# A change to a kernel

A Trainium2 kernel in raw Bass. Each change is traced through the code before it is run; then its result is given, and at the end why.

## The inputs

From the reference program:

~~~python
D_MODEL = 1024
BATCH = 1
SEQ = 256
DEPTH = 2
N_MEM = 256
HEAD_DIM = 64
MIX_WIDTH = D_MODEL
MEM_HEADS = 4
MEM_WIDTH = MEM_HEADS * HEAD_DIM
MAIN_WIDTH = MIX_WIDTH - MEM_WIDTH
SB_HEADS = MAIN_WIDTH // HEAD_DIM
CONV_WIDTH = 3
D_FF = -(-8 * D_MODEL // (3 * 256)) * 256
N_A_LAYERS = DEPTH // 2
N_B_LAYERS = DEPTH - N_A_LAYERS
BLOCK_Q = 128
EPS = 1e-6
DEPTH_2 = 1
GRID_W = 64
CTX_LEN = 256
N_MOD = 6
SGU_WIDTH = 1024
SGU_CHUNK = 128
SGU_GROUPS = 8
SGU_GROUP_DIM = SGU_WIDTH // SGU_GROUPS
GLA_HEADS = 4
GLA_KEY_DIM = D_MODEL // 2
GLA_VAL_DIM = D_MODEL
GLA_HEAD_K = GLA_KEY_DIM // GLA_HEADS
GLA_HEAD_V = GLA_VAL_DIM // GLA_HEADS
GLA_RANK = 16
GLA_GATE_NORMALIZER = 16.0
GLA_CHUNK = 64
D_FF_2 = 2816
CONV_K = 3
IN_SPLITS = (SGU_WIDTH, SGU_WIDTH, GLA_KEY_DIM, GLA_VAL_DIM, D_MODEL, D_MODEL, GLA_KEY_DIM, GLA_VAL_DIM, 2 * GLA_RANK)
D_IN = sum(IN_SPLITS)
OFF_KVG = sum(IN_SPLITS[:6])
_drawn_inputs = setup_inputs
def setup_inputs(seed=0):
    out = dict(first_inputs(seed))
    for name, value in second_inputs(seed + 1).items():
        if name != "x":
            out[name + "_2"] = value
    return out
def setup_inputs(seed=0):
    import zlib
    import numpy as np
    out = dict(_drawn_inputs(seed))
    spreads = {}
    factors = {'kv_norm': 17.176,
     'ffn_norm': 3.302,
     'mem_norm': 8.0,
     'final_norm': 2.761,
     'ctx_2': 3.027,
     'c_ctx_2': 4.365,
     'b_ada_2': 5.273,
     'sgu_ln_g_2': 26.73,
     'sgu_ln_b_2': 200.0,
     'sgu_b_2': 13.506,
     'gla_w2_2': 3.039,
     'gla_b2_2': 8.0,
     'gla_norm_g_2': 15.176,
     'ffn_conv_b_2': 64.0,
     'norm2_g_2': 5.302}
    for name, (base, spread) in spreads.items():
        noise = np.random.default_rng([zlib.crc32(name.encode()), seed]).standard_normal(out[name].shape)
        drawn = base * np.exp(spread * noise) if base else spread * noise
        out[name] = __import__('jax').numpy.asarray(drawn.astype(out[name].dtype))
    for name, factor in factors.items():
        out[name] = (out[name] * factor).astype(out[name].dtype)
    return out
~~~

## The kernel

This version passes the check below. Parts that the changes do not touch are left out, as marked.

~~~python
from contextlib import ExitStack
from itertools import chain
import numpy as np
import concourse.bass as bass
from concourse import mybir
P = 128
D = 1024
KC = D // P
T = 256
TT = T // P
FF = 2816
FC = FF // P
# ... lines 13 to 17 left out
NMOD = 48
# ... lines 19 to 21 left out
ROWS, COLS = 4, 64
# ... lines 23 to 31 left out
AX = mybir.AxisListType.X
FFN_SLOTS = 3 * FC
STAGES = [("mem_k0", 2), ("mem_v0", 2), ("a_q", 2), ("a_c", MC), ("a_u", MC), ("a_b", MC), ("w_o0", KC),
# ... lines 35 to 38 left out
          ("r", KC), ("ga", KC), ("gb", KC), ("br_a", KC), ("br_b", KC), ("w_o2", KC), ("ffn2", FFN_SLOTS)]
# ... lines 40 to 54 left out
for _n in range(N_SLOTS):
    LOADS.append(("slot", _n))
    LOADS += [("mod", _a) for _a in MODS_AFTER.get(_n, ())]
# ... lines 58 to 66 left out
def gate_slot(l, j):
    return AT[f"ffn{l}"] + (2 * j if j < 2 else 4 + 3 * (j - 2))
def up_slot(l, j):
    return gate_slot(l, j) + 1
def down_slot(l, j):
    return gate_slot(l, j + 2) + 2 if j + 2 < FC else AT[f"ffn{l}"] + FFN_SLOTS - (FC - j)
VEC_PARTS = [("mem_norm", 8), ("mix0", 8), ("mix1", 8), ("kv", 8), ("ffn0", 8), ("ffn1", 8), ("final", 8),
             ("norm1", 8), ("norm2", 8), ("final2", 8), ("conv", 3 * MC), ("b_ada", NMOD),
             ("gla_b2", 2 * GH), ("gla_g", 8), ("sgu_g", 8), ("sgu_b", 8), ("fconv", 9 * FC), ("fconv_b", FC), ("halves", 2)]
VEC_AT, VEC_N = {}, 0
for _name, _n in VEC_PARTS:
    VEC_AT[_name] = VEC_N
    VEC_N += _n
CHAINS = {
    "inverse_rms": ("quartered", "rs_ln", "rs_square", "rs"),
# ... lines 82 to 87 stand in the diff
    "decay_dve": ("decay_min", "decay", "scan", "decay_left", "kd"),
    "scores_dve": ("sc", "sc_sum"),
    "vs_dve": ("vs_stats", "vs_var", "vs_unit"),
    "x_added": ("x_add_even", "x_add"),
    "conv_dve": ("conv1", "conv2"),
    "zeroed": ("init", "cu_zero", "img_zero"),
    "modulation": ("mod_dot", "mod"),
    "spatial_dve": ("sg_bias", "sg_scaled", "sg_gated", "sg_lo"),
}
SEMAPHORE = {name: chain for chain, names in CHAINS.items() for name in names}
class Signals:
# ... lines 99 to 106 left out
    def mark(self, name, *index, by=1):
        sem = SEMAPHORE.get(name, name)
        self.count[sem] = self.count.get(sem, 0) + by
        assert (name, *index) not in self.value, (name, index)
        self.value[(name, *index)] = self.count[sem]
        return self.sem(name), by
    def past(self, name, *index):
        return self.sem(name), self.table[(name, *index)] if self.table else 1
class Pace:
    def __init__(self):
        self.at = 1
    def to(self, step):
        while self.at < step:
            self.at += 1
# ... lines 121 to 141 left out
def norm_low(tag, k):
    return ("norm_lo_dve", tag, k)
# ... lines 144 to 146 left out
def build(nc, table, stream, vec, xT, memT, ctxT, c_rows, sq_consts, masks, scan_mask, sgu_bc, sgu_wT, gla_w2, out):
    pe, act, dve, pool, sp = nc.tensor, nc.scalar, nc.vector, nc.gpsimd, nc.sync
    with ExitStack() as ctx:
        def sb(name, shape, dt=F32):
            return ctx.enter_context(nc.sbuf_tensor(name, shape, dt))
        signals = Signals(nc, ctx, table)
        mark, past = signals.mark, signals.past
        raw = [sb(f"raw{r}", [P, D]) for r in range(RAW)]
        w_hi = [sb(f"w_hi{r}", [P, D], F32R) for r in range(RING)]
        w_lo = [sb(f"w_lo{r}", [P, D], F32R) for r in range(RING)]
        X = sb("X", [P, KC, T])
        H = (sb("H_hi", [P, KC, T], F32R), sb("H_lo", [P, KC, T], F32R))
        Y = (sb("Y_hi", [P, KC, T], F32R), sb("Y_lo", [P, KC, T], F32R))
        SQ = sb("SQ", [P, KC, T])
        RS = sb("RS", [P, 2, T])
        G = [(sb(f"G_hi{i}", [P, T], F32R), sb(f"G_lo{i}", [P, T], F32R)) for i in range(2)]
        GF = sb("GF", [P, T])
        consts = sb("consts", [P, 3 * P])
        mask_sb = sb("mask_sb", [P, 3, P], U32)
        scan_m = sb("scan_m", [P, T])
        V = sb("V", [P, VEC_N])
        MOD = sb("MOD", [P, NMOD, 2])
        GS = sb("GS", [P, 3, KC])
        CROW = sb("CROW", [P, D])
        EPS_COL = sb("EPS_COL", [P, 1])[:]
        small = sb("small", [P, 64])
        W2 = sb("W2", [P, 512])
        LR = sb("LR", [P, 2, T])
        with ExitStack() as shared:
            ARENA = shared.enter_context(nc.sbuf_tensor("ARENA", [P, 24832], F32))
# ... lines 177 to 183 stand in the diff
            v = ARENA[:, at:at + n]
            if len(shape) == 1:
                return v
            names = "abc"[:len(shape)]
            return v.rearrange(f"p ({' '.join(names)}) -> p {' '.join(names)}",
                               **{names[i]: shape[i] for i in range(1, len(shape))})
        PS = ctx.enter_context(nc.psum_tensor("PS", [P, 8, 512], F32))
        IDENT, ONES, TRI = (consts[:, k * P:(k + 1) * P] for k in range(3))
        causal = mask_sb[:, 0]
        MEM = area(0, KC, T)
# ... lines 194 to 217 left out
        CKI, CKD = KI, KD
        ST = [area(at, 2 * GH, 256) for at in (16384, 18432, 12288)]
        ST_LAST = [CROW[:, k * 256:(k + 1) * 256] for k in range(GH)] + [two[:, k] for two in (LR, RS) for k in range(2)]
        SC = KD
        SCF = SC.rearrange("p d h (t c) -> p d (h t) c", t=TT)
        LA = SQ[:].rearrange("p (d h) t -> p d h t", d=2)
        KDT = SQ[:].rearrange("p c (a t) -> p (c a) t", a=2)
        RS4 = QD[:, 0]
        DEC = small[:, 32:64].rearrange("p (d h n) -> p d h n", d=2, h=GH)
        IMGS = area(0, 2, ROWS + 2, COLS + 2)
# ... lines 228 to 233 stand in the diff
            return V[:, at:at + 1]
        SH1, SC1, G1, SH2, SC2, G2 = (lambda c, b=0, k=k: MOD[:, 8 * k + c, b:b + 1] for k in range(6))
        def state(m, i):
            return ST[m][:, i] if m < GN - 1 else ST_LAST[i]
        def conv_sum(j):
            return PS[:, 2 * (j % 2), T:2 * T].rearrange("p (r c) -> p r c", r=ROWS)
        def up_product(j):
            return PS[:, 2 * (j % 2) + 1, T:2 * T]
        def in_flight(g):
            g = g % IN_FLIGHT
# ... lines 244 to 254 left out
        def sync_program():
# ... lines 256 to 258 left out
            for i, (kind, n) in enumerate(LOADS):
# ... lines 260 to 264 left out
                if (kind, n) == ("slot", 1):
                    sp.dma_start(X[:], xT).then_inc(*mark("x_in", by=16))
# ... lines 267 to 279 left out
        def pe_program():
# ... lines 281 to 295 left out
            def tall(o, h, ready=None, within=None, order=range(KC)):
                nonlocal n
                r = slot()
                for k in order:
                    if ready:
                        pe.wait_ge(*past(*ready[k]))
                    if within and k == KC - 2:
                        within()
                    w = slice(k * P, (k + 1) * P)
                    last = mm3(o, w_hi[r][:, w], w_lo[r][:, w], h[0][:, k], h[1][:, k], k == order[0], k == order[-1])
                last.then_inc(*mark("used", n))
                n += 1
            def wide(outs, h, width, part):
# ... lines 309 to 319 left out
                last.then_inc(*mark("used", n))
                n += 1
            def project(stage, count, h, release, side=None, ready=None, steps=1, order=range(KC)):
                assert n == AT[stage], (stage, n)
                for i in range(count):
                    b = bank_of(n)
                    claim(b)
                    tall(PS[:, b, 0:T], h, ready if i == 0 else None, order=order)
                    emptied[b] = [release(i)]
                    if side:
                        side.step(steps)
# ... lines 331 to 357 left out
            def residual_sum(l):
                claim(4)
                pe.wait_ge(*past("sq_sum", l, KC - 1))
                mm(PS[:, 4, 0:T], ONES, SQ[:, 0]).then_inc(*mark("sum", f"res{l}"))
                emptied[4] = [("rs", f"res{l}")]
# ... lines 363 to 412 left out
            def down(l, j):
# ... lines 414 to 423 left out
                last.then_inc(*mark("used", n))
# ... lines 425 to 629 left out
            def launch_norms():
# ... lines 631 to 637 left out
                pe.wait_ge(*past("rs", "mem0"))
# ... lines 639 to 664 left out
            project("mem_k1", 2, Y, lambda i: ("km", 1, i), side, [norm_low("mem1", k) for k in range(KC)])
            project_tokens("mem_v1", 256, Y, (0, 1), ("vm", 1), side)
            project("b_qm", 2, H, lambda i: ("qm", 1, i), None, [norm_low("mix1", k) for k in range(KC)])
# ... lines 668 to 670 left out
            kv_ready = [norm_low("kv", k) for k in range(KC)]
            for i in range(MC):
                b = bank_of(n)
                claim(b)
                tall(PS[:, b, 0:T], Y, kv_ready if i == 0 else None)
# ... lines 676 to 680 left out
            project("ctx_lr", 1, CX, lambda i: ("lr", 0), side, [norm_low("ctx", k) for k in range(KC)])
# ... lines 682 to 692 left out
            project("lr", 1, H2, lambda i: ("lr", 1), side, [norm_low("norm1", k) for k in range(KC)])
            project("k", GH, H2, lambda i: ("kb", 1, i), side)
            project("q", GH, H2, lambda i: ("qb", i), side)
            project_tokens("v0", 512, H2, (0, 1), ("vb", 1, 0), side)
            project_tokens("v1", 512, H2, (2, 3), ("vb", 1, 1), side)
            side.finish()
            side = Side(linear_attention())
            project("u", KC, H2, lambda i: ("u", i), side)
            project_tokens("vs0", 512, H2, (0, 1), ("vsb", 0), side)
            project_tokens("vs1", 512, H2, (2, 3), ("vsb", 1), side)
            project("r", KC, H2, lambda i: ("r", i), side)
            project("ga", KC, H2, lambda i: ("ga", i), side)
            project("gb", KC, H2, lambda i: ("gb", i), side)
            project("br_a", KC, Y2, lambda i: ("br_a", i), side, [("sg_lo", c // 2) for c in range(KC)])
# ... lines 707 to 723 stand in the diff
                down(2, j - 2)
            down(2, FC - 2)
            down(2, FC - 1)
            assert n == N_SLOTS
            sum_squares("out")
        def act_program():
            n = 0
            def exp_set():
                act.preload_act_table_set("natural_log_exp_and_others")
            def fill():
# ... lines 734 to 736 left out
                at = raw_of("slot", n)
                act.wait_ge(*past(f"loaded{at}", "slot", n))
                if n >= RING:
                    act.wait_ge(*past("used", n - RING))
                act.activation(w_hi[n % RING][:], raw[at][:], ACT.Copy).then_inc(*mark("hi", n))
                n += 1
            def squares(tag, src, ready, at=SQ):
                for c in range(0, KC, 2):
                    if ready:
                        act.wait_ge(*past(*ready[c // 2]))
                    act.activation(at[:, c:c + 2], src[:, c:c + 2], ACT.Square).then_inc(*mark("sq", tag, c // 2))
            def power(tag, dst, src, scale, ready):
                act.wait_ge(*past(*ready))
                act.activation(dst, src, ACT.Ln, bias=EPS_COL, scale=scale).then_inc(*mark("rs_ln", tag))
                act.wait_ge(*past("rs_ln", tag))
                act.activation(dst, dst, ACT.Exp, scale=-0.5).then_inc(*mark("rs", tag))
            def copy_quarters(tag, b=4):
                act.wait_ge(*past("quarters", tag))
                act.activation(RS_OF[tag], PS[:, b, 0:T], ACT.Copy).then_inc(*mark("quartered", tag))
            def inverse_rms(tag, b=4):
                if tag in RS_OF:
                    power(tag, RS_OF[tag], PS[:, b, 0:T], 1.0 / (32 * D), ("sum", tag))
                else:
                    power(tag, RS[:, 0], PS[:, b, 0:T], 1.0 / D, ("sum", tag))
            def norm_his(tag, dst, shift=None, via=SQ):
                for c in range(KC + 1):
                    if c:
                        k = c - 1
                        act.wait_ge(*past("norm", tag, k))
                        if shift is None:
                            act.activation(dst[0][:, k], via[:, k], ACT.Copy).then_inc(*mark("norm_hi", tag, k))
                        else:
                            act.activation(dst[0][:, k], via[:, k], ACT.Identity,
                                           bias=shift(k)).then_inc(*mark("norm_hi", tag, k))
                    yield
            def whole(task, fills=0):
                left = KC + 1 - fills
                while True:
                    left -= 1
                    if fills and -fills <= left < 0:
                        fill()
                    if next(task, "end") == "end":
                        return
# ... lines 780 to 782 left out
            def project(stage, count, evac, side=None, steps=1, then=None):
                for i in range(count):
                    evac(i, AT[stage] + i)
                    if then and i == count - 1:
                        then(i)
                    fill()
                    if then and i != count - 1:
                        then(i)
                    if side:
                        side.step(steps)
            def copied(dst, name, *index):
                def evac(i, s):
                    act.wait_ge(*past("used", s))
                    act.activation(dst[:, i], PS[:, bank_of(s), 0:T], ACT.Copy).then_inc(*mark(name, *index, i))
                return evac
            def keep_lr(s):
                def evac(i, at):
                    act.wait_ge(*past("used", at))
                    act.activation(LR[:, s], PS[:, bank_of(at), 0:T], ACT.Copy).then_inc(*mark("lr", s))
                return evac
            def left(i, s):
                pass
            def project_tokens(stage, width, dst, banks, name, index, side, steps=1):
                parts = KC * width // D
                for part in range(parts):
                    if part == parts - 1:
                        act.wait_ge(*past("used", AT[stage] + part))
                        act.activation(dst, PS[:, banks[0]:banks[1] + 1, 0:width],
                                       ACT.Copy).then_inc(*mark(name, *index))
                    fill()
                    side.step(steps)
            def memory_attention(l):
# ... lines 815 to 826 left out
                for h in range(MEMH):
# ... lines 828 to 830 left out
                    act.activation(PT[:, h], PS[:, bs[h]], ACT.Copy).then_inc(*mark("ma_pt", l, h))
                for c in range(2):
                    yield from pace.to(10 + l + c)
                    act.wait_ge(*past("ma_out", l, c))
                    act.activation(Y_MEM[l][0][:, MC + c], PS[:, 4 + c, 0:T],
                                   ACT.Copy).then_inc(*mark("ma_hi", l, c))
                yield from pace.to(12 + l)
            def residual_square(l, into=None, g=None):
                def then(i):
                    act.wait_ge(*past("added", l, i))
                    act.activation(SQ[:, i], X[:, i], ACT.Square).then_inc(*mark("res_sq", l, i))
                    if into is not None:
                        act.activation(into[0][:, i], X[:, i], ACT.Copy, scale=g(i)).then_inc(*mark("h_hi", l, i))
                return then
            def hidden(l, j):
                act.wait_ge(*past("hidden", l, j))
                if j > 1:
                    act.wait_ge(*past("used", down_slot(l, j - 2)))
                act.activation(G[j % 2][0][:], up_product(j), ACT.Copy).then_inc(*mark("g_hi", l, j))
# ... lines 850 to 853 left out
            def ffn(l, tail=None):
                for j in range(FC):
                    beside = tail if j >= FC - 6 else None
                    act.wait_ge(*past("gate", l, j))
                    act.activation(GF[:], GF[:], ACT.Silu).then_inc(*mark("silu", l, j))
# ... lines 859 to 876 left out
            def stick_group(g):
# ... lines 878 to 886 left out
                act.activation(LN[:, hs], LN[:, hs], ACT.Ln, bias=1.0).then_inc(*mark("softplus", g))
# ... lines 888 to 891 left out
            def stick_outputs():
                pace = Pace()
                for c in range(1, MC, 2):
                    yield from pace.to(14 + c)
                    act.wait_ge(*past("so", c))
                    act.activation(H[0][:, c - 1:c + 1], PS[:, 2 + c // 2].rearrange("p (c t) -> p c t", c=2),
                                   ACT.Copy).then_inc(*mark("so_hi", c // 2))
# ... lines 899 to 907 left out
            def block1_end():
# ... lines 909 to 912 left out
                act.activation(RS[:, 0], PS[:, 4, 0:T], ACT.Copy).then_inc(*mark("quartered", "final"))
# ... lines 914 to 918 left out
                act.activation(RS[:, 1], LR[:, 1], ACT.Exp, scale=-1.0).then_inc(*mark("rs_square", "final"))
                act.activation(RS[:, 0], LR[:, 1], ACT.Exp, scale=-0.5).then_inc(*mark("rs", "final"))
# ... lines 921 to 924 left out
                act.activation(RS[:, 1], RS[:, 1], ACT.Exp, scale=-0.5).then_inc(*mark("rs", "norm1"))
                yield from pace.to(8)
                yield from norm_his("norm1", H2, lambda c: SH1(c))
            def log_decays(s, tmp, pace):
                for d in range(2):
                    yield from pace.to(2 + d)
                    act.wait_ge(*past("decay_z", s, d))
                    for hh in range(GH):
                        act.activation(tmp[:, d, hh], PS[:, 4 + 2 * d + hh // 2, (hh % 2) * T:(hh % 2 + 1) * T],
                                       ACT.Abs, bias=gain("gla_b2", d * GH + hh)).then_inc(*mark("decay_abs", s, d, hh))
# ... lines 935 to 937 left out
                    act.activation(tmp[:, d], tmp[:, d], ACT.Ln, bias=1.0).then_inc(*mark("decay_ln", s, d))
# ... lines 939 to 941 left out
            def transposed_kd(s, pace, steps):
                for d in range(2):
                    yield from pace.to(steps[d])
                    act.wait_ge(*past("kd_turned", s, d))
                    act.activation(KDT[:, 8 * d:8 * d + 8],
                                   PS[:, 4 + 2 * d:6 + 2 * d].rearrange("p b (i t) -> p (b i) t", i=4),
                                   ACT.Copy).then_inc(*mark("kdt", s, d))
            def context_states():
# ... lines 950 to 955 left out
                for i in range(2):
                    yield from pace.to(16 + i)
                    act.wait_ge(*past("ctx_state", i))
                    act.activation(ST[0][:, 4 * i:4 * i + 4],
                                   PS[:, 4 + 2 * i:6 + 2 * i].rearrange("p b (i v) -> p (b i) v", i=2),
                                   ACT.Copy).then_inc(*mark("st0", i))
# ... lines 962 to 973 left out
            def spatial_high(c):
                act.wait_ge(*past("sg_gated", c // 2))
                act.activation(Y2[0][:, c - 1:c + 1], UB[:, c - 1:c + 1], ACT.Copy).then_inc(*mark("sg_hi", c // 2))
# ... lines 977 to 1021 left out
            def ob_split(hh):
                act.wait_ge(*past("ob", hh))
                act.activation(H2[0][:, 2 * hh:2 * hh + 2], SQ[:, 2 * hh:2 * hh + 2],
                               ACT.Copy).then_inc(*mark("ob_hi", hh))
            exp_set()
            act.wait_ge(*past("vec_in"))
            for half in range(2):
                act.wait_ge(*past(f"mem_half{half}"))
                for k in range(4 * half, 4 * half + 4):
                    act.activation(Y[0][:, k], MEM[:, k], ACT.Copy,
                                   scale=gain("mem_norm", k)).then_inc(*mark("norm_hi", "mem0", k))
# ... lines 1033 to 1048 left out
            act.wait_ge(*past("used", AT["mem_v0"] + 1))
# ... lines 1050 to 1054 left out
            def conv_first(i):
                act.wait_ge(*past("cu", i))
                act.activation(CV[:, i], CU[:, i, 0:T], ACT.Copy,
                               scale=gain("conv", i)).then_inc(*mark("conv0", i))
            def gated_hi(i):
                act.wait_ge(*past("gated", i))
                act.activation(Y[0][:, i], CV[:, i], ACT.Copy).then_inc(*mark("gated_hi", i))
# ... lines 1062 to 1073 left out
            def mix1_norm():
# ... lines 1075 to 1078 left out
                yield from norm_his("mix1", H)
# ... lines 1080 to 1082 left out
            side = Side(norm_his("kv", Y))
# ... lines 1084 to 1102 left out
            project("w_o1", KC, left, then=residual_square(1, H2, lambda c: gain("ffn1", c)))
# ... lines 1104 to 1118 left out
            side.finish()
            side = Side(linear_attention())
            project("u", KC, copied(UB, "u"), side)
            project_tokens("vs0", 512, VSB[:, :, 0:512], (0, 1), "vsb", (0,), side)
            project_tokens("vs1", 512, VSB[:, :, 512:1024], (2, 3), "vsb", (1,), side)
            project("r", KC, copied(RB, "r"), side)
            project("ga", KC, copied(GA, "ga"), side)
            project("gb", KC, copied(GB, "gb"), side)
            project("br_a", KC, left, side)
            side.finish()
            def merged_hi(i):
# ... lines 1130 to 1148 stand in the diff
                act.activation(GF[:], PS[:, 2 * (j % 2), T:2 * T], ACT.Gelu).then_inc(*mark("gelu", j))
            for j in range(FC):
                conv_gate(j)
                if j:
                    conv_value(j - 1)
                fill()
                fill()
                if j:
                    hidden(2, j - 1)
                if j > 1:
                    fill()
            conv_value(FC - 1)
            fill()
            hidden(2, FC - 1)
            fill()
            exp_set()
            squares("out", X, [("x_add", 2, c) for c in range(KC // 2)])
            copy_quarters("out")
            inverse_rms("out")
        def dve_program():
            n = 0
            def fill():
                nonlocal n
                if n < N_SLOTS and lo_by(n) == "lo_dve":
                    dve.wait_ge(*past("hi", n))
                    dve.tensor_tensor(w_lo[n % RING][:], raw[raw_of("slot", n)][:], w_hi[n % RING][:],
                                      ALU.subtract).then_inc(*mark("lo_dve", n))
# ... lines 1176 to 1178 left out
            def modulation(a):
                at = raw_of("mod", a)
                dve.wait_ge(*past(f"loaded{at}", "mod", a))
# ... lines 1182 to 1184 left out
                if a < CTX_MODS:
                    if a:
                        dve.wait_ge(*past("mod_dot", a - 1, 1))
                    dve.scalar_tensor_tensor(SQ[:, 0:4].rearrange("p c t -> p (c t)"), raw[at][:], 1.0, CTX_ROW,
                                             ALU.mult, ALU.mult,
                                             accum_out=MOD[:, a, 1:2]).then_inc(*mark("mod_dot", a, 1))
                    dve.wait_ge(*past("mod_dot", a, 1))
                dve.scalar_tensor_tensor(raw[at][:], raw[at][:], 1.0, CROW[:], ALU.mult, ALU.mult,
                                         accum_out=MOD[:, a, 0:1]).then_inc(*mark("mod_dot", a, 0))
                if a % KC == KC - 1:
                    k, both = a // KC, 2 if a < CTX_MODS else 1
                    group, at = slice(KC * k, KC * k + KC), VEC_AT["b_ada"] + KC * k
                    dve.wait_ge(*past("mod_dot", a, 0))
                    dve.tensor_tensor(MOD[:, group, 0:both], MOD[:, group, 0:both],
                                      V[:, at:at + KC].unsqueeze(2).to_broadcast([P, KC, both]),
                                      ALU.add).then_inc(*mark("mod", k))
            def norms(tag, src, g, rs, dst, shift=None, via=SQ):
                dve.wait_ge(*past("rs", rs[0]))
                for c in range(KC + 1):
                    if c < KC:
                        dve.scalar_tensor_tensor(via[:, c], src[:, c], g(c), rs[1], ALU.mult,
                                                 ALU.mult).then_inc(*mark("norm", tag, c))
                    if c:
                        k = c - 1
                        if shift is not None:
                            dve.wait_ge(*past("norm_hi", tag, k))
                            dve.scalar_tensor_tensor(dst[1][:, k], via[:, k], shift(k), dst[0][:, k], ALU.add,
                                                     ALU.subtract).then_inc(*mark("norm_lo_dve", tag, k))
                        else:
                            dve.wait_ge(*past("norm_hi", tag, k))
                            dve.tensor_tensor(dst[1][:, k], via[:, k], dst[0][:, k],
                                              ALU.subtract).then_inc(*mark("norm_lo_dve", tag, k))
                    yield
            def whole(task, fills=0):
                left = KC + 1 - fills
                while True:
                    left -= 1
                    if fills and -fills <= left < 0:
                        fill()
                    if next(task, "end") == "end":
                        return
# ... lines 1226 to 1237 left out
            def project(stage, count, evac, side=None, then=None):
                for i in range(count):
                    evac(i, AT[stage] + i)
                    if then and i == count - 1:
                        then(i)
                    fill()
                    if then and i != count - 1:
                        then(i)
                    if side:
                        side.step()
            def memory_attention(l):
# ... lines 1249 to 1269 left out
                for c in range(2):
                    yield from pace.to(10 + l + c)
                    dve.wait_ge(*past("ma_hi", l, c))
                    dve.tensor_tensor(Y_MEM[l][1][:, MC + c], PS[:, 4 + c, 0:T], Y_MEM[l][0][:, MC + c],
                                      ALU.subtract).then_inc(*mark("ma_lo", l, c))
                yield from pace.to(12 + l)
            def residual(l, scale=None):
                def evac(i, s):
                    dve.wait_ge(*past("used", s))
                    if scale is None:
                        dve.tensor_tensor(X[:, i], PS[:, bank_of(s), 0:T], X[:, i],
                                          ALU.add).then_inc(*mark("added", l, i))
                    else:
                        dve.scalar_tensor_tensor(X[:, i], PS[:, bank_of(s), 0:T], scale(i), X[:, i], ALU.mult,
                                                 ALU.add).then_inc(*mark("added", l, i))
                return evac
            def residual_low(l, into, g):
                def then(i):
                    dve.wait_ge(*past("h_hi", l, i))
                    dve.scalar_tensor_tensor(into[1][:, i], X[:, i], g(i), into[0][:, i], ALU.mult,
                                             ALU.subtract).then_inc(*mark("h_lo", l, i))
                return then
            def hidden_low(l, j):
                dve.wait_ge(*past("g_hi", l, j))
                dve.tensor_tensor(G[j % 2][1][:], up_product(j), G[j % 2][0][:],
                                  ALU.subtract).then_inc(*mark("g_lo", l, j))
            def ffn(l, tail=None):
                dve.wait_ge(*past("rs", f"res{l}"))
                for j in range(FC):
                    side = tail if j >= FC - 6 else None
                    p = j % 2
                    dve.wait_ge(*past("used", gate_slot(l, j)))
                    if j:
                        dve.wait_ge(*past("hidden", l, j - 1))
                    dve.tensor_tensor(GF[:], PS[:, 2 * p, 0:T], RS[:, 0], ALU.mult).then_inc(*mark("gate", l, j))
# ... lines 1305 to 1308 left out
                    dve.wait_ge(*past("used", up_slot(l, j)))
                    dve.wait_ge(*past("silu_rs", l, j))
                    dve.tensor_tensor(up_product(j), PS[:, 2 * p + 1, 0:T], GF[:],
                                      ALU.mult).then_inc(*mark("hidden", l, j))
# ... lines 1313 to 1326 left out
            def add_down(l, scale=None):
                dve.wait_ge(*past("used", down_slot(l, FC - 1)))
                for b in range(KC // 2):
                    two = slice(2 * b, 2 * b + 2)
                    if scale is None:
                        dve.tensor_tensor(X[:, two], PS[:, 4 + b].rearrange("p (a t) -> p a t", a=2), X[:, two],
                                          ALU.add).then_inc(*mark("x_add", l, b))
                    else:
                        dve.scalar_tensor_tensor(X[:, 2 * b], PS[:, 4 + b, 0:T], scale(2 * b), X[:, 2 * b], ALU.mult,
                                                 ALU.add).then_inc(*mark("x_add_even", l, b))
                        dve.scalar_tensor_tensor(X[:, 2 * b + 1], PS[:, 4 + b, T:2 * T], scale(2 * b + 1),
                                                 X[:, 2 * b + 1], ALU.mult,
                                                 ALU.add).then_inc(*mark("x_add", l, b))
            def stick_group(g):
# ... lines 1341 to 1350 left out
                dve.scalar_tensor_tensor(LN[:, hs], ZS[:, hs], 0.0, LN[:, hs], ALU.max,
                                         ALU.add).then_inc(*mark("minus_log_not", g))
# ... lines 1353 to 1360 left out
                dve.scalar_tensor_tensor(ZS[:, hs], PS[:, 6:8, 0:NB], -1.0, ZS[:, hs], ALU.mult,
                                         ALU.add).then_inc(*mark("log_a", g))
# ... lines 1363 to 1369 left out
            def stick_outputs():
                pace = Pace()
                for c in range(1, MC, 2):
                    yield from pace.to(14 + c)
                    dve.wait_ge(*past("so_hi", c // 2))
                    dve.tensor_tensor(H[1][:, c - 1:c + 1], PS[:, 2 + c // 2].rearrange("p (c t) -> p c t", c=2),
                                      H[0][:, c - 1:c + 1], ALU.subtract).then_inc(*mark("so_lo", c // 2))
            def scaled_gain(i, k, b, name):
                at = VEC_AT[name]
                dve.scalar_tensor_tensor(GS[:, i], MOD[:, 8 * k:8 * k + 8, b], 1.0, V[:, at:at + 8], ALU.add,
                                         ALU.mult).then_inc(*mark("gs", i))
# ... lines 1381 to 1388 left out
            def context_norm():
                dve.wait_ge(*past("mod", 1))
                scaled_gain(0, 1, 1, "norm1")
                scaled_gain(1, 1, 0, "norm1")
                dve.wait_ge(*past("gs", 1))
                f = VEC_AT["final"]
                dve.tensor_tensor(GS[:, 1], GS[:, 1], V[:, f:f + KC], ALU.mult).then_inc(*mark("gs_final"))
# ... lines 1396 to 1405 left out
            def block1_end():
# ... lines 1407 to 1411 left out
                dve.tensor_tensor(RS[:, 1], PS[:, 5, 0:T], RS[:, 1], ALU.mult).then_inc(*mark("norm_square"))
                dve.wait_ge(*past("rs", "norm1"))
                dve.tensor_tensor(RS[:, 1], RS[:, 0], RS[:, 1], ALU.mult).then_inc(*mark("rs_both"))
# ... lines 1415 to 1426 left out
            def log_decays(s, tmp, pace, steps):
# ... lines 1428 to 1435 left out
                for d in range(2):
# ... lines 1437 to 1442 left out
                    for hh in range(GH):
# ... lines 1444 to 1447 left out
                        dve.tensor_tensor_scan(dst, first, src, 0.0, ALU.mult,
                                               ALU.add).then_inc(*mark("scan", s, d, hh))
# ... lines 1450 to 1456 left out
            def context_states():
# ... lines 1458 to 1463 left out
                for c in range(KC):
                    dve.scalar_tensor_tensor(SB[:, c], PS[:, 4 + c // 4, (c % 4) * P:(c % 4 + 1) * P], gain("sgu_b", c),
                                             SB[:, c], ALU.mult, ALU.add).then_inc(*mark("sg_bias", c))
                for d in range(2):
# ... lines 1468 to 1470 left out
                    dve.tensor_tensor(CKD[:, d], LA[:, d, :, e:e + 1].to_broadcast([P, GH, T]), LA[:, d],
                                      ALU.subtract).then_inc(*mark("decay_left", 0, d))
# ... lines 1473 to 1485 left out
            def vs_units():
                mv = small[:, 24:28].rearrange("p (t a) -> p t a", t=2)
                dve.wait_ge(*past("rs", "sgu"))
# ... lines 1489 to 1491 left out
            def spatial_gated(c):
                two = slice(c - 1, c + 1)
                dve.wait_ge(*past("sg", c // 2))
                for k in range(2):
                    v = PS[:, 3, k * T:(k + 1) * T].rearrange("p (t q) -> p t q", t=TT)
                    dve.scalar_tensor_tensor(v, v, gain("sgu_g", c - 1 + k),
                                             SB[:, c - 1 + k].unsqueeze(1).to_broadcast([P, TT, P]), ALU.mult,
                                             ALU.add).then_inc(*mark("sg_scaled", c // 2, k))
# ... lines 1500 to 1503 left out
            def spatial_low(c):
                two = slice(c - 1, c + 1)
                dve.wait_ge(*past("sg_hi", c // 2))
                dve.tensor_tensor(Y2[1][:, two], UB[:, two], Y2[0][:, two],
                                  ALU.subtract).then_inc(*mark("sg_lo", c // 2))
            def states(step, half):
                for i in (2 * half, 2 * half + 1, GH + 2 * half, GH + 2 * half + 1):
# ... lines 1511 to 1516 left out
                    dve.scalar_tensor_tensor(state(step + 1, i), ST[step][:, i], DEC[:, d, hh, cn:cn + 1],
                                             PS[:, 4 + i // 2, (i % 2) * 256:(i % 2 + 1) * 256], ALU.mult,
                                             ALU.add).then_inc(*mark("st", step, i))
            def kept_decay(d):
# ... lines 1521 to 1524 left out
                dve.tensor_tensor(k4, b4[:, :, e:e + 1].to_broadcast([P, GH * GN, GCH]), b4,
                                  ALU.subtract).then_inc(*mark("decay_left", 1, d))
# ... lines 1527 to 1544 left out
            def linear_attention():
# ... lines 1546 to 1577 left out
                dve.tensor_tensor(SC[:, 0], SC[:, 0], SC[:, 1], ALU.add).then_inc(*mark("sc_sum"))
# ... lines 1579 to 1602 left out
            def ob_low(hh):
                two = slice(2 * hh, 2 * hh + 2)
                dve.wait_ge(*past("ob_hi", hh))
                dve.tensor_tensor(H2[1][:, two], SQ[:, two], H2[0][:, two],
                                  ALU.subtract).then_inc(*mark("ob_lo", hh))
            dve.memset(EPS_COL, EPS).then_inc(*mark("init", 0))
            dve.wait_ge(*past("vec_in"))
            for half in range(2):
                dve.wait_ge(*past(f"mem_half{half}"))
                for k in range(4 * half, 4 * half + 4):
                    dve.wait_ge(*past("norm_hi", "mem0", k))
                    dve.scalar_tensor_tensor(Y[1][:, k], MEM[:, k], gain("mem_norm", k), Y[0][:, k], ALU.mult,
                                             ALU.subtract).then_inc(*mark("norm_lo_dve", "mem0", k))
# ... lines 1616 to 1627 left out
            dve.wait_ge(*past("rs", "mem0"))
            for i in range(2):
                dve.wait_ge(*past("used", AT["mem_k0"] + i))
# ... lines 1631 to 1636 left out
            def conv_input(i, s):
                dve.wait_ge(*past("used", s))
# ... lines 1639 to 1641 left out
            def conv_rest(i):
                dve.wait_ge(*past("conv0", i))
                dve.scalar_tensor_tensor(CV[:, i], CU[:, i, 1:T + 1], gain("conv", MC + i), CV[:, i], ALU.mult,
                                         ALU.add).then_inc(*mark("conv1", i))
                dve.wait_ge(*past("conv1", i))
                dve.scalar_tensor_tensor(CV[:, i], CU[:, i, 2:T + 2], gain("conv", 2 * MC + i), CV[:, i], ALU.mult,
                                         ALU.add).then_inc(*mark("conv2", i))
            def gate_b(i, s):
                dve.wait_ge(*past("used", s))
                dve.wait_ge(*past("conv2", i))
                dve.tensor_tensor(CV[:, i], PS[:, bank_of(s), 0:T], CV[:, i], ALU.mult).then_inc(*mark("gated", i))
            def gated_low(i):
                dve.wait_ge(*past("gated_hi", i))
                dve.tensor_tensor(Y[1][:, i], CV[:, i], Y[0][:, i], ALU.subtract).then_inc(*mark("gated_lo", i))
# ... lines 1656 to 1659 left out
            project("a_u", MC, conv_input, side, then=conv_rest)
            project("a_b", MC, gate_b, side, then=gated_low)
            side.finish()
            project("w_o0", KC, residual(0), then=residual_low(0, H, lambda c: gain("ffn0", c)))
            ffn(0, Side(memory_norm(), context_norm()))
            add_down(0)
            side = Side(nothing(2), norms("mix1", X, lambda c: gain("mix1", c), ("mix1", RS[:, 0]), H))
# ... lines 1667 to 1681 left out
            project("w_o1", KC, residual(1), then=residual_low(1, H2, lambda c: gain("ffn1", c)))
# ... lines 1683 to 1692 left out
            def branch_a(i, s):
                dve.wait_ge(*past("used", s))
# ... lines 1695 to 1697 left out
            side.finish()
            dve.wait_ge(*past("mod", 4))
            scaled_gain(2, 4, 0, "norm2")
            def branch_b(i, s):
                dve.wait_ge(*past("used", s))
                dve.wait_ge(*past("sig_b"))
                dve.tensor_tensor(GB[:, i], PS[:, bank_of(s), 0:T], GB[:, i], ALU.mult).then_inc(*mark("br_b", i))
                dve.wait_ge(*past("br_b", i))
                dve.tensor_tensor(GB[:, i], GA[:, i], GB[:, i], ALU.add).then_inc(*mark("merged", i))
            def merged_low(i):
# ... lines 1708 to 1717 stand in the diff
                    r0, c0 = t // 3, t % 3
                    if m:
                        dve.wait_ge(*past("taps", j, m - 1))
                    dve.scalar_tensor_tensor(conv_sum(j), IMGS[:, j % 2, r0:r0 + ROWS, c0:c0 + COLS],
                                             gain("fconv", j + t * FC), conv_sum(j), ALU.mult,
# ... lines 1723 to 1736 stand in the diff
                if j > 1:
                    fill()
            conv_value(FC - 1)
            fill()
            hidden_low(2, FC - 1)
            fill()
            dve.wait_ge(*past("mod", 5))
            add_down(2, lambda c: G2(c))
            dve.wait_ge(*past("rs", "out"))
            for c in range(KC):
                dve.scalar_tensor_tensor(OUT[:, c], X[:, c], gain("final2", c), RS[:, 0], ALU.mult,
                                         ALU.mult).then_inc(*mark("final", c))
        def pool_program():
            n = 0
            def fill():
                nonlocal n
                if n < N_SLOTS and lo_by(n) == "lo_pool":
                    pool.wait_ge(*past("hi", n))
                    pool.tensor_tensor(w_lo[n % RING][:], raw[raw_of("slot", n)][:], w_hi[n % RING][:],
                                       ALU.subtract).then_inc(*mark("lo_pool", n))
# ... lines 1757 to 1765 left out
            def square_sum(l, i):
# ... lines 1767 to 1769 left out
                if i:
                    pool.tensor_tensor(SQ[:, 0], SQ[:, 0], SQ[:, i], ALU.add).then_inc(*mark("sq_sum", l, i))
# ... lines 1772 to 1780 left out
            def ffn(l):
                for j in range(FC):
                    pool.wait_ge(*past("silu", l, j))
                    pool.tensor_tensor(GF[:], GF[:], RS[:, 0], ALU.mult).then_inc(*mark("silu_rs", l, j))
# ... lines 1785 to 1804 left out
            def linear_attention():
# ... lines 1806 to 1809 left out
                for half in range(2):
                    yield from pace.to(36 + 2 * half)
                    pool.wait_ge(*past("rs", f"head{half}"))
# ... lines 1813 to 1852 left out
def layout(i):
# ... lines 1854 to 1856 left out
    at = np.cumsum([0, 8, 8, 4, 8, 8, 8, 4, 8])
# ... lines 1858 to 1918 left out
~~~

## The check

Each version is built for the chip and then run in the instruction-level simulator with its race detector on. The run must end, and the outputs must be finite and agree with the reference within bounds. A version can fail by a data race, a semaphore race, a deadlock, NaN or inf, wrong values, a read of memory that it has not written, or a refusal by the build. The simulator fills memory that was never written with NaN and refuses most reads of bytes that still belong to an earlier tile.

## Change 1, to the kernel above

~~~diff
--- before.py
+++ after.py
@@ -82,6 +82,8 @@
     "stick_act": ("z_abs", "z_exp", "softplus", "a"),
     "decay_act": ("decay_abs", "decay_exp", "decay_ln", "kd_exp", "q_exp", "k_exp", "dec"),
     "conv_act": ("img", "conv_mid"),
+    "shift_act": ("shift_hi", "bias"),
+    "shift_dve": ("shift_lo", "scaled"),
     "gates_act": ("vs_gelu", "u_gelu", "sig_r", "sig_a", "sig_b"),
     "memory_dve": ("ma_max0", "ma_max", "ma_rc", "ma_prob", "ma_lo"),
     "stick_dve": ("z_kept", "minus_log_not", "log_not_first", "log_not", "log_a", "am_part", "am"),
@@ -177,7 +179,8 @@
         sb("below", [P, 15488])
         CX_lo, CX_hi = sb("CX_lo", [P, KC, T], F32R), sb("CX_hi", [P, KC, T], F32R)
         CX = (CX_hi, CX_lo)
-        sb("above", [P, 24832 - 19584])
+        U_lo, U_hi = sb("U_lo", [P, KC, T + 2], F32R), sb("U_hi", [P, KC, T + 2], F32R)
+        sb("above", [P, 24832 - 19584 - 2 * KC * (T + 2)])
         def area(at, *shape):
             n = int(np.prod(shape))
             assert at + n <= 24832
@@ -228,6 +231,9 @@
         OUT = area(0, KC, T)
         H2, Y2 = Y, H
         RS_COLS = small[:, 32:34]
+        SHIFTED = small[:, 0:4]
+        SH2_COLS = MOD[:, 24:32, 0:1].to_broadcast([P, KC, 2])
+        U_TOKENS = (U_hi[:, :, 0:T], U_lo[:, :, 0:T])
         RS_OF = {"mem0": RS[:, 1], "mix0": RS[:, 0], "mix1": RS[:, 0], "ctx": LR[:, 1], "out": RS[:, 0]}
         def gain(name, c):
             at = VEC_AT[name] + c
@@ -707,17 +713,17 @@
             side.finish()
             project("br_b", KC, H2, lambda i: ("br_b", i), None, [("ob_lo", c // 2) for c in range(KC)])
             project("w_o2", KC, Y2, lambda i: ("added", 2, i), None, [("merged_lo", i) for i in range(KC)])
-            residual_sum(2)
-            def conv_gate_up(j, ready=None):
+            def conv_gate_up(j, ready=None, within=None):
                 p = j % 2
                 claim(2 * p)
                 assert n == gate_slot(2, j)
-                tall(PS[:, 2 * p, 0:T], H2, ready)
+                tall(PS[:, 2 * p, 0:T + 2], (U_hi, U_lo), ready, within)
                 emptied[2 * p] = [("gelu", j)]
                 claim(2 * p + 1)
-                tall(PS[:, 2 * p + 1, 0:T], H2)
+                tall(PS[:, 2 * p + 1, 0:T + 2], (U_hi, U_lo))
                 emptied[2 * p + 1] = [("g_lo", 2, j)]
-            conv_gate_up(0, [norm_low("norm2", k) for k in range(KC)])
+            pe.wait_ge(*past("shift_lo"))
+            conv_gate_up(0, [("h_lo", 2, k) for k in range(KC)], lambda: residual_sum(2))
             conv_gate_up(1)
             for j in range(2, FC):
                 conv_gate_up(j)
@@ -1130,19 +1136,32 @@
                 act.wait_ge(*past("merged", i))
                 act.activation(Y2[0][:, i], GB[:, i], ACT.Copy).then_inc(*mark("merged_hi", i))
             project("br_b", KC, left, then=merged_hi)
-            project("w_o2", KC, left, then=residual_square(2))
+            act.wait_ge(*past("gs", 2))
+            act.wait_ge(*past("mod", 3))
+            act.activation(U_hi[:, :, T:T + 2], SH2_COLS, ACT.Copy).then_inc(*mark("shift_hi"))
+            project("w_o2", KC, left, then=residual_square(2, U_TOKENS, lambda c: GS[:, 2, c:c + 1]))
             inverse_rms("res2")
-            whole(norm_his("norm2", H2, lambda c: SH2(c)))
             act.preload_act_table(ACT.Gelu)
             def conv_gate(j):
                 b = 2 * (j % 2)
                 img = PS[:, b, 0:T].rearrange("p (r c) -> p r c", r=ROWS)
+                inner = IMGS[:, j % 2, 1:ROWS + 1, 1:COLS + 1]
+                bias = SHIFTED[:, j % 2:j % 2 + 1]
                 act.wait_ge(*past("used", gate_slot(2, j)))
+                act.activation(bias, PS[:, b, T:T + 1], ACT.Copy).then_inc(*mark("bias", j, 0))
+                act.wait_ge(*past("bias", j, 0))
+                act.wait_ge(*past("scaled", j, 0))
                 act.wait_ge(*past("taps", j - 2, 7) if j > 1 else past("img_zero"))
-                act.activation(IMGS[:, j % 2, 1:ROWS + 1, 1:COLS + 1], img, ACT.Copy).then_inc(*mark("img", j))
-                act.activation(conv_sum(j), img, ACT.Identity, bias=gain("fconv_b", j),
+                act.activation(inner, img, ACT.Identity, bias=bias).then_inc(*mark("img", j))
+                act.wait_ge(*past("img", j))
+                act.activation(conv_sum(j), inner, ACT.Identity, bias=gain("fconv_b", j),
                                scale=gain("fconv", j + 4 * FC)).then_inc(*mark("conv_mid", j))
             def conv_value(j):
+                act.wait_ge(*past("used", up_slot(2, j)))
+                if j > 1:
+                    act.wait_ge(*past("hidden", 2, j - 2))
+                act.activation(SHIFTED[:, 2 + j % 2:3 + j % 2], PS[:, 2 * (j % 2) + 1, T:T + 1],
+                               ACT.Copy).then_inc(*mark("bias", j, 1))
                 act.wait_ge(*past("taps", j, 7))
                 if j:
                     act.wait_ge(*past("hidden", 2, j - 1))
@@ -1708,10 +1727,18 @@
                 dve.wait_ge(*past("merged_hi", i))
                 dve.tensor_tensor(Y2[1][:, i], GB[:, i], Y2[0][:, i], ALU.subtract).then_inc(*mark("merged_lo", i))
             project("br_b", KC, branch_b, then=merged_low)
-            project("w_o2", KC, residual(2, lambda c: G1(c)))
+            dve.memset(IMGS, 0.0).then_inc(*mark("img_zero"))
             dve.wait_ge(*past("gs", 2))
-            whole(norms("norm2", X, lambda c: GS[:, 2, c:c + 1], ("res2", RS[:, 0]), H2, lambda c: SH2(c)))
-            dve.memset(IMGS, 0.0).then_inc(*mark("img_zero"))
+            dve.wait_ge(*past("mod", 3))
+            dve.wait_ge(*past("shift_hi"))
+            dve.tensor_tensor(U_lo[:, :, T:T + 2], SH2_COLS, U_hi[:, :, T:T + 2],
+                              ALU.subtract).then_inc(*mark("shift_lo"))
+            project("w_o2", KC, residual(2, lambda c: G1(c)),
+                    then=residual_low(2, U_TOKENS, lambda c: GS[:, 2, c:c + 1]))
+            def scaled(j, i):
+                half = PS[:, 2 * (j % 2) + i, 0:T]
+                dve.wait_ge(*past("used", gate_slot(2, j) + i))
+                dve.tensor_tensor(half, half, RS[:, 0], ALU.mult).then_inc(*mark("scaled", j, i))
             def conv_taps(j):
                 dve.wait_ge(*past("conv_mid", j))
                 for m, t in enumerate((0, 1, 2, 3, 5, 6, 7, 8)):
@@ -1723,14 +1750,19 @@
                                              ALU.add).then_inc(*mark("taps", j, m))
             def conv_value(j):
                 dve.wait_ge(*past("gelu", j))
-                dve.wait_ge(*past("used", up_slot(2, j)))
-                dve.tensor_tensor(up_product(j), PS[:, 2 * (j % 2) + 1, 0:T], GF[:],
-                                  ALU.mult).then_inc(*mark("hidden", 2, j))
+                dve.wait_ge(*past("bias", j, 1))
+                dve.wait_ge(*past("scaled", j, 1))
+                dve.scalar_tensor_tensor(up_product(j), PS[:, 2 * (j % 2) + 1, 0:T],
+                                         SHIFTED[:, 2 + j % 2:3 + j % 2], GF[:], ALU.add,
+                                         ALU.mult).then_inc(*mark("hidden", 2, j))
+            dve.wait_ge(*past("rs", "res2"))
             for j in range(FC):
                 if j:
                     conv_value(j - 1)
+                scaled(j, 0)
                 fill()
                 conv_taps(j)
+                scaled(j, 1)
                 fill()
                 if j:
                     hidden_low(2, j - 1)
~~~

### Trace

1. The hunks in order.
- CHAINS: new semaphores `shift_act` (shift_hi, bias) and `shift_dve` (shift_lo, scaled).
- SBUF: `U_lo`, `U_hi` [P, 8, 258] F32R, carved from `above`.
- Views: `SHIFTED = small[:, 0:4]`, `SH2_COLS` (MOD columns 24..31, broadcast to 2), `U_TOKENS`.
- PE: gate and up matmuls write `0:T + 2` from U; `residual_sum(2)` moves into the first `tall` as `within`; new wait on shift_lo; ready becomes h_lo.
- ACT: U_hi shift columns; `residual_square` writes U_hi; `norm_his` goes; `conv_gate` and `conv_value` copy PSUM column T into SHIFTED; conv_mid reads `inner`.
- DVE: `img_zero` memset moves before w_o2; U_lo shift columns; `norms("norm2")` goes; new `scaled(j, i)`; `conv_value` adds the shift; new wait on ("rs", "res2").

2. Space. `above` was 24832 - 19584 = 5248 words; U takes 2 * 8 * 258 = 4128, leaving 1120. The total is unchanged: below 15488, CX 4096, U at arena words 19584..23711. `area` users of that range include ST[1] at 18432..20479. The first U write is the shift_hi copy, after ACT's `project("br_b", ..., then=merged_hi)`, which waits on merged. The places of GA, GB, RB, UB are left out, so whether U or IMGS (words 0..791) overlaps a buffer still read then cannot be settled.

3. Shapes. The matmul output is 258 fp32 columns, within one 512-column bank; `h[0][:, k]` is [P, 258]. U columns 0..255 come from h_hi and h_lo for every k, columns 256..257 from shift_hi and shift_lo. PE waits on shift_lo, and DVE's shift_lo waits on shift_hi; `ready[k]` covers h_lo, which waits on h_hi. Every U byte is written before it is read.

4. Arithmetic. Before: hidden input = X * GS * RS + SH2. Now W^T(X*GS) * RS + W^T SH2, with RS per token (column), so the two agree. Column 256 holds W^T SH2 and is not scaled, since `half` is `0:T`. RS[:, 0] is ready through `dve.wait_ge(*past("rs", "res2"))`.

5. Moved `residual_sum(2)`. It writes bank 4 at k = 6, inside the group open in bank 0; a different bank, so the group's written-bits stay. It waits on ("sq_sum", 2, 7), which needs res_sq 7, which needs added 7, which needs only the last w_o2 slot. No cycle arises here.

6. Does column T survive until it is copied? `conv_sum(j)` is `PS[:, 2p, T:2T]`, overlapping column 256. ACT copies the bias, waits on ("bias", j, 0), and only later writes conv_sum. `up_product(j)` overlaps column 256 of bank 2p+1; DVE waits on ("bias", j, 1) first. Reuse of SHIFTED[0:2]: bias j+2 follows `act.wait_ge(*past("img", j))`. Reuse of SHIFTED[2:4]: closed by the wait on ("hidden", 2, j - 2).

7. Deadlock, trips j = 0, 1. ACT conv_gate(0) needs scaled(0,0), which needs the gate slot and rs. DVE conv_taps(0) needs conv_mid 0. DVE then runs scaled(0,1). At j = 1, DVE conv_value(0) needs gelu 0 and bias(0,1), both from ACT conv_value(0), which ACT runs after conv_gate(1):
- ACT order: `conv_gate(j)` then `if j: conv_value(j - 1)`.
- DVE order as printed: `if j: conv_value(j - 1)` then `scaled(j, 0)`.
ACT conv_gate(1) holds at `act.wait_ge(*past("scaled", 1, 0))`. DVE reaches `scaled(1, 0)` only after `conv_value(0)`, whose first line is `dve.wait_ge(*past("gelu", 0))`.

8. Where is gelu 0 marked? In ACT `conv_value(j)`: `act.activation(GF[:], PS[:, 2 * (j % 2), T:2 * T], ACT.Gelu).then_inc(*mark("gelu", j))`. The ACT loop is unchanged:
`conv_gate(j)`, `if j: conv_value(j - 1)`, fills, `hidden(2, j - 1)`.
At j = 0 only conv_gate(0) and two fills run. At j = 1 conv_gate(1) comes before conv_value(0). So gelu 0 is issued only after conv_gate(1) passes all its waits.

9. Can a counter value meet either wait early? The wait on ("scaled", 1, 0) is on `shift_dve`, incremented only by DVE in order: shift_lo = 1, scaled(0,0) = 2, scaled(0,1) = 3, scaled(1,0) = 4. ACT needs 4; DVE has posted 3 when it enters conv_value(0). The wait on gelu 0 uses a semaphore marked by ACT; no printed chain holds "gelu" (gates_act lists vs_gelu and u_gelu, not gelu), so it needs 1 and stands at 0. Neither wait can pass. ACT waits on DVE, DVE waits on ACT. In the old code conv_gate(1) waited only on `used` and `img_zero`, so the cycle is new, and it closes on every schedule. PE then stalls at `claim(0)` for j = 2, which needs gelu 0.

10. What is met before this, on trip j = 0? In conv_gate(0) ACT reads `PS[:, 0, T:T + 1]` after waiting only on ("used", gate_slot(2, 0)). DVE `scaled(0, 0)` reads and writes `PS[:, 0, 0:T]` after the same wait and the wait on rs. The columns are disjoint, the bank is the same. The Trainium skill, "PSUM — Partial Sum Buffer", states that two engines on one bank and quadrant at once collide even at disjoint columns. Is there an order? ACT runs `inverse_rms("res2")`, marking rs, then the table preload, then the bias copy. DVE waits on rs, which precedes the bias copy, and `scaled` has no wait on ("bias", j, 0). ACT waits on scaled only after the copy. No line orders the bias copy with scaled(0,0): a bank conflict on bank 0, all 128 partitions, at j = 0.

11. How close in time? The last matmuls of gate 0 (k = 6, 7) follow the residual sum at once, so `used` fires before rs, which needs Ln and Exp. On rs, DVE starts scaled(0,0) over 256 columns while ACT loads the Gelu table, about 1.3 µs by the Trainium skill, "ScalarE: Activation LUTs", and then copies. The two may not overlap in time, yet no semaphore orders them, and the check counts unordered accesses, bank conflicts among them.

12. Remaining places. Bank 2p+1: the bias(j,1) read at column 256 waits on `used` of the up slot, not on scaled(j,1); gelu never comes, so this pair is not reached past j = 0. Removed waits: `norms` carried the wait on rs, now restored; the wait on gs 2 is kept. `GS[:, 2]` on ACT is covered by ("gs", 2). The memset of IMGS precedes ACT's write through `img_zero`.

13. Weighing. Two faults stand. The unordered ACT read and DVE write on bank 0 at j = 0 (step 10) comes earlier in program order, but it is a bank conflict on disjoint bytes whose overlap depends on timing (step 11). The cycle at j = 1 (steps 7 to 9) follows from printed lines alone and is certain on every schedule. The certain fault ranks first: the forecast is a deadlock between ACT's wait on ("scaled", 1, 0) and DVE's wait on ("gelu", 0), with the bank conflict as the second candidate.

Verdict before the run: it deadlocks (chance of passing: 2 in 100).

### Result

The version failed with a data race.

~~~text
PsumBankConflict: PSUM bank conflict (core 0): DVE READ(PS) and the earlier Activation READ(PS) both use PSUM bank 0, partitions 0-31, and nothing orders them: the earlier instruction is Activation instruction #751 and engine DVE is only synchronized with Activation instructions through #750.
Prior Instruction I-12326 : ACT Activation wait:S[used]>=291 out=[dt.float32@small_set:[[64, 128], [1, 1]]] in=[dt.float32@PS_set+256:[[4096, 128], [1, 1]], 0, 1, 0] func=ActivationFunctionType.Copy  update:S[shift_act]++1
Current Instruction I-14842 : DVE TensorTensor wait:S[used]>=291 out=[dt.float32@PS_set:[[4096, 128], [1, 256]]] in=[dt.float32@PS_set:[[4096, 128], [1, 256]], dt.float32@RS_set:[[512, 128], [1, 256]]] op=AluOpType.mult  update:S[shift_dve]++1
~~~

## Trying a fix

Step 10 found it: Activation #751 is the bias copy of `PS_set+256`, and DVE's `TensorTensor` on bank 0 is `scaled(0, 0)`, synchronized only through #750. Order both bias/scaled pairs (step 12 names the second) and break the cycle of steps 7 to 9.

~~~diff
--- before.py
+++ after.py
@@ -1161,4 +1161,5 @@
                 if j > 1:
                     act.wait_ge(*past("hidden", 2, j - 2))
+                act.wait_ge(*past("scaled", j, 1))
                 act.activation(SHIFTED[:, 2 + j % 2:3 + j % 2], PS[:, 2 * (j % 2) + 1, T:T + 1],
                                ACT.Copy).then_inc(*mark("bias", j, 1))
@@ -1739,4 +1740,6 @@
                 half = PS[:, 2 * (j % 2) + i, 0:T]
                 dve.wait_ge(*past("used", gate_slot(2, j) + i))
+                if i == 0:
+                    dve.wait_ge(*past("bias", j, 0))
                 dve.tensor_tensor(half, half, RS[:, 0], ALU.mult).then_inc(*mark("scaled", j, i))
             def conv_taps(j):
@@ -1758,7 +1761,7 @@
             dve.wait_ge(*past("rs", "res2"))
             for j in range(FC):
+                scaled(j, 0)
                 if j:
                     conv_value(j - 1)
-                scaled(j, 0)
                 fill()
                 conv_taps(j)
~~~

Bank 2p now goes bias copy, scaled, img; bank 2p+1 goes scaled, bias copy, hidden. Issuing `scaled(j, 0)` before `conv_value(j - 1)` lets ACT pass `conv_gate(j)` and reach the gelu that DVE awaits. ACT's new wait names the preceding trip's scaling, so it closes no cycle. The remaining risk is the left-out ring handling, or a numerical or memory fault that lies beyond the first conflict; a pass is likely. Chance of passing: 85 in 100.

The patched version passed the check.

The run confirms that, with all three hunks in, no conflict and no deadlock is left; the patched version was not run on a chip, and no hunk was tested alone. The patch cures the fault and keeps the whole change. It gives up a possible overlap: VectorE's gate scaling now waits for ScalarE's bias copy, and on bank 2p+1 the copy waits for the scaling. No printed place is left to mend.

## Why change 1 failed

The rule comes from the message: two engines on one bank and quadrant with nothing ordering them are refused, reads included. Before the change there was no `scaled`, and `conv_taps` waited on conv_mid before touching the bank.

A chip is exposed too: accesses that overlap in time raise `PSUM_COLLISION` and corrupt data; whether this pair overlaps was not measured.

The trace's deadlock follows from the failing code but was never reached.

The trace in hindsight. Step 10 found the reported pair; step 13 ranked it wrongly: "a bank conflict on disjoint bytes whose overlap depends on timing". That assumed the check needs overlap in time, against step 11's own words, "the check counts unordered accesses". The missing order is fixed by the printed waits, so the report is as certain as the cycle. Both instructions belong to trip j = 0, and both must execute before ScalarE can pass its wait on ("scaled", 0, 0), let alone reach the one on ("scaled", 1, 0). With two certain faults, the earlier decides.

Step 12 says the bank 2p+1 pair is "not reached past j = 0"; it is not reached even at j = 0, because ScalarE's `conv_value(0)` follows the blocked `conv_gate(1)`. The counts of steps 2 and 9 hold.

To carry over. When a change makes a second engine touch a PSUM bank in the same 32-partition quadrant, even one extra column, check that semaphores order the two accesses, directly or through other waits. A missing order is reported whatever the timing, so it ranks ahead of a deadlock that can close only after both accesses have been made.
